# A change to a kernel

A Trainium2 kernel in raw Bass. Each change is traced through the code before it is run; then its result is given, and at the end why.

## The inputs

From the reference program:

~~~python
D_MODEL = 1024
BATCH = 1
SEQ = 256
DEPTH = 2
GRID_W = 64
CTX_LEN = 256
N_MIXERS = 2
HEAD_DIM = 64
NORM_EPS = 1e-6
ATTN_SCALE = HEAD_DIM ** -0.5
A_HEADS = 16
A_KV_HEADS = 4
A_GROUP = A_HEADS // A_KV_HEADS
A_WIDTH = A_HEADS * HEAD_DIM
A_KV_WIDTH = A_KV_HEADS * HEAD_DIM
A_IN = 2 * A_WIDTH + 2 * A_KV_WIDTH
ROPE_THETA = 10000.0
ROPE_AXIS_DIM = HEAD_DIM // 2
ROPE_HALF = ROPE_AXIS_DIM // 2
Q_BLOCK = 128
B_HEADS = 16
B_WIDTH = B_HEADS * HEAD_DIM
B_IN = 4 * B_WIDTH
WIN_R = 8
WIN_C = 16
N_A_LAYERS = (DEPTH + N_MIXERS - 1) // N_MIXERS
N_B_LAYERS = DEPTH // N_MIXERS
N_HEADS = 16
HEAD_DIM_2 = D_MODEL // N_HEADS
MOBA_BLOCK = 256
MOBA_TOPK = 3
N_BUCKETS = 32
MAX_DISTANCE = 128
D_FF = 2816
N_EXPERTS = 8
TOP_K = 2
D_FF_EXPERT = 3584
N_DENSE = (DEPTH + 1) // 2
N_MOE = DEPTH // 2
RMS_EPS = 1e-6
NEG_BIG = -1e30
_drawn_inputs = setup_inputs
def setup_inputs(seed=0):
    out = dict(first_inputs(seed))
    for name, value in second_inputs(seed + 1).items():
        if name != "x":
            out[name + "_2"] = value
    return out
def setup_inputs(seed=0):
    import zlib
    import numpy as np
    out = dict(_drawn_inputs(seed))
    spreads = {}
    factors = {'norm_g': 8.0,
     'a_q_norm_g': 4.456,
     'a_k_norm_g': 8.0,
     'b_rpb': 34.095,
     'final_norm_2': 7.937}
    for name, (base, spread) in spreads.items():
        noise = np.random.default_rng([zlib.crc32(name.encode()), seed]).standard_normal(out[name].shape)
        drawn = base * np.exp(spread * noise) if base else spread * noise
        out[name] = __import__('jax').numpy.asarray(drawn.astype(out[name].dtype))
    for name, factor in factors.items():
        out[name] = (out[name] * factor).astype(out[name].dtype)
    return out
~~~

## The kernel

This version passes the check below. Parts that the changes do not touch are left out, as marked.

~~~python
from contextlib import ExitStack
import numpy as np
import concourse.bass as bass
from concourse import mybir
ALU = mybir.AluOpType
ACT = mybir.ActivationFunctionType
AX = mybir.AxisListType
F32 = mybir.dt.float32
F32R = mybir.dt.float32r
I32 = mybir.dt.int32
U32 = mybir.dt.uint32
P = 128
D = 1024
CH = D // P
TOK = 256
TT = TOK // P
HEADS, HD = 16, 64
PAIRS = HEADS // 2
KVH = 4
GRID_W = 64
GROWS = TOK // GRID_W
RPB_R, RPB_C = 15, 31
BUCKETS = 32
FF = 2816
EXP, FE = 8, 3584
UW = 2048
NRAW, NSPLIT = 3, 3
# ... lines 28 to 34 stand in the diff
V_NORM, V_BMOD, V_MIX, V_FFN, V_C = 0, 16, 64, 80, 96
NVEC = 112
def shape_constants():
    f = np.float32
# ... lines 39 to 46 left out
    c0 = np.clip(col - 8, 0, GRID_W - 16)[:, None]
    kc = np.arange(GRID_W)[None, :]
    near = np.where((kc >= c0) & (kc < c0 + 16), 0.0, NEG)
# ... lines 50 to 52 left out
    keep = np.concatenate([np.eye(P), near, strict, np.where(strict > 0, 0.0, NEG), causal], 1).astype(f)
# ... lines 54 to 62 left out
def build(nc, A, out, dbg=None, stop=None):
    scratch = nc.dram_tensor("t5_rows", [HEADS, T5W], F32, kind="Internal").ap()
    a_w_in, a_w_out = A["a_w_in"][0], A["a_w_out"][0]
    b_w_in, b_w_out = A["b_w_in"][0], A["b_w_out"][0]
# ... lines 67 to 81 stand in the diff
    columns("qkv0", w_qkv[0])
    columns("o0", w_o[0])
    at["ff"] = len(units)
    ff_at = {}
    def ff_unit(kind, j):
        ff_at[kind, j] = len(units)
        if kind == 2:
            units.append((ff2[j * 256:(j + 1) * 256, :].rearrange("(c p) n -> p c n", p=P), 2))
        else:
            w = ff1 if kind == 1 else ff3
            units.append((w[:, j * 256:(j + 1) * 256].rearrange("(c p) n -> p c n", p=P), 8))
# ... lines 93 to 98 left out
    columns("qkv1", w_qkv[1])
    columns("o1", w_o[1])
    NS = len(units)
    blocks_of = {"a_in": [4] * 5, "a_out": [4] * 2, "b_in": [4] * 8, "b_out": [2] * 2, "qkv0": [4, 4, 4, 4, 2, 2],
                 "o0": [2] * 2, "qkv1": [4, 4, 4, 4, 2, 2], "o1": [2] * 2}
# ... lines 104 to 115 stand in the diff
                for kind, who in ((1, "act"), (3, "dve")):
                    group_engine.append(who)
                    used_by[ff_at[kind, j]] = ("group_product_ready", len(group_engine))
                single += 1
                used_by[ff_at[2, j]] = ("w_used", single)
            continue
# ... lines 122 to 130 stand in the diff
    top = ExitStack()
    with top:
        semaphores = {}
        def sem(name):
            if name not in semaphores:
                semaphores[name] = top.enter_context(nc.semaphore(name))
            return semaphores[name]
        def sb(name, shape, dt=F32, ctx=top):
            return ctx.enter_context(nc.sbuf_tensor(name, shape, dt))
        bank = [top.enter_context(nc.psum_tensor(f"bank{i}", [P, 512], F32)) for i in range(8)]
# ... lines 141 to 143 left out
        xs = sb("xs", [P, 2 * TT, D])
# ... lines 145 to 147 left out
        eye = ident[:, 0:P]
# ... lines 149 to 154 left out
        gate_b = sb("gate_b", [P, 2, D])
# ... lines 156 to 163 left out
        work = sb("work", [P, 4, 512], F32, ahead)
        mod = sb("mod", [P, 2, 2 * CH, 2], F32, ahead)
# ... lines 166 to 175 left out
        z_a = sb("z_a", [P, CH, 2 * TOK], F32, lay_a)
# ... lines 177 to 179 left out
        gate_row = sb("gate_row", [4, D], F32, lay_a)
# ... lines 181 to 185 left out
        v_b = sb("v_b", [P, 2 * TT, D], F32, lay_b)
# ... lines 187 to 192 left out
        v_2 = sb("v_2", [P, TT, D], F32, lay_2)
# ... lines 194 to 209 left out
        y_e = sb("y_e", [P, D])
# ... lines 211 to 240 left out
        def x_done_in(name):
            return emptied["dve"], emptied_by(group_at[name] + sum(blocks_of[name]) - 1)[1]
        def wait_used(eng, m):
            name, n = used_by[m]
            eng.wait_ge(sem(name), n)
# ... lines 246 to 248 left out
        hi_ready, lo_ready, w_used = sem("w_hi_ready"), sem("w_lo_ready"), sem("w_used")
# ... lines 250 to 252 left out
        product = sem("group_product_ready")
        emptied = {"act": sem("bank_emptied_act"), "dve": sem("bank_emptied_dve")}
        def attention_plan():
            plans = {}
            ua = []
            for p in range(PAIRS):
                for t in range(TT):
                    for par in range(2):
                        ua.append((2 * p + par, [(t, t * P, 0, 2 * TOK, 0)], p))
            for p in range(PAIRS):
                for par in range(2):
                    ua.append((2 * p + par, [(t, TOK + t * P, TOK, TOK, t * TOK) for t in range(TT)], PAIRS + p))
# ... lines 265 to 293 left out
        for role in ("gated", "out_hi", "out_lo"):
            signals[role] = {st: plans[st][-1][2] + 1 for st in "absm"}
        stage_sem = {role: sem(role) for role in signals}
# ... lines 297 to 305 stand in the diff
            u = plans[st]
            return {i: u[i][2] for i in range(len(u)) if i + 1 == len(u) or u[i + 1][2] != u[i][2]}
        def group_starts(st):
# ... lines 309 to 313 left out
        def _(sp):
            def load_unit(n):
                ap, a = units[n]
# ... lines 317 to 319 left out
            def load_near_bias():
                rpb = A["b_rpb"].tensor
                for h in range(HEADS):
                    if h >= 2:
                        sp.wait_ge(sem("b_bias_used"), 4 * (h // 2 - 1) + 3 + h % 2)
                    for t in range(TT):
                        for half in range(2):
                            r = 2 * t + 1 - half
                            src = bass.AP(rpb, h * RPB_R * RPB_C + (7 - r) * RPB_C + 15 - (GRID_W - 1),
                                          [[1, GRID_W], [RPB_C, GROWS], [1, GRID_W]])
                            dst = bias_r[half * GRID_W:(half + 1) * GRID_W, h % 2, t, :]
                            sp.dma_start(dst.rearrange("p (r c) -> p r c", r=GROWS), src)\
                              .then_inc(sem(f"near_bias_landed_{h % 2}"), 16)
            def load_t5_bias():
                sp.wait_ge(sem("t5_rows_stored"), 16)
                for h in range(HEADS):
                    if h >= 2:
                        sp.wait_ge(sem("m_bias_used"), h - 1)
                    for t, c0, n in ((0, 0, P), (1, P, TOK)):
                        src = bass.AP(scratch.tensor, h * T5W + P * (1 - t), [[1, P], [1, n]])
                        sp.dma_start(bias_t[:, h % 2, c0:c0 + n], src).then_inc(sem(f"t5_bias_landed_{h % 2}"), 16)
            for n in range(NS):
                if (done("a") and n == at["b_in"] + 2) or (done("b") and n == at["qkv0"] + 2):
                    break
                if n == at["b_out"] + 3:
                    wait_used(sp, last_unit["b_in"])
                    load_near_bias()
                if n == at["o1"] + 3:
                    wait_used(sp, last_unit["qkv1"])
                    load_t5_bias()
                load_unit(n)
            if stop:
                sp.wait_ge(sem({"a": "a_x_done", "b": "b_x_done", "f": "bank_emptied_dve"}[stop]), {"a": 8, "b": 4, "f": x_done_in("o1")[1]}[stop])
# ... lines 353 to 355 left out
            def load_expert_unit(v, n, kind, j, half, e):
                if kind == 2:
                    src = A["e_w2_2"][0, e, j * 512:(j + 1) * 512, half * 512:(half + 1) * 512]
                else:
                    src = A["e_w1_2" if kind == 1 else "e_w3_2"][0, e, half * 512:(half + 1) * 512, j * 512:(j + 1) * 512]
                src = src.rearrange("a (c p) n -> p (a c) n", p=P) if len(src.shape) == 3 else src.rearrange("(c p) n -> p c n", p=P)
                sp.wait_ge(x_raw_free, v * NV + n + 1)
                sp.dma_start(ring6(raw, raw_x, n, 4), src).then_inc(x_landed[n % 6], 16)
# ... lines 364 to 385 left out
        def _(act):
            state = {"split": 0}
            def load(dst, src, name, n=16):
                act.dma_start(dst, src).then_inc(sem(name), n)
            vec = work[:, 0, 0:P]
            rows = [(V_NORM, A["norm_g"].rearrange("l (c p) -> (l c) p", p=P)),
# ... lines 392 to 396 left out
            for r0, src in rows:
                load(vec[r0:r0 + src.shape[0], :], src, "vectors_landed")
            load(ident[:], A["keep"], "constants_landed")
            load(work[:, 1, 0:4 * HD], A["once"], "constants_landed")
            load(work[0:BUCKETS, 2, 0:T5W], A["onehot"], "t5_landed")
            load(work[0:BUCKETS, 3, 0:HEADS], A["rel_bias_2"], "t5_landed")
# ... lines 403 to 407 left out
            for w in range(2):
                load(gate_b[:, w, :], bass.AP(A["b_mod"].tensor, 2 * D, [[0, P], [1, D]]), "gate_bias_landed")
            def split(upto):
                while state["split"] < min(upto, NS):
                    m = state["split"]
                    act.wait_ge(landed[m % NRAW], 16 * (m // NRAW + 1))
                    if m >= NSPLIT:
                        wait_used(act, m - NSPLIT)
                    nc.scalar.activation(w_hi[:, m % NSPLIT, :], raw[:, m % NRAW, :], ACT.Copy).then_inc(hi_ready, 1)
                    state["split"] += 1
# ... lines 418 to 422 left out
            nc.scalar.activation(silu_c[:].rearrange("p c w -> p w c"),
                                 vec_t[:, V_C:V_C + 2 * CH].rearrange("p (w c) -> p w c", w=2),
                                 ACT.Silu).then_inc(sem("silu_c_ready"), 1)
# ... lines 426 to 432 stand in the diff
                    act.wait_ge(sem("gate_spread"), 4)
                nc.scalar.activation(mod_row_of(cb), mod_bank(l, cb)[0:4, :], ACT.Copy).then_inc(sem("mod_row_ready"), 1)
            for cb in range(6):
                split(at["mod0"] + 2 * cb + 4)
                keep_mod_row(0, cb)
            def norm(st, tiles, x_done, read_before):
# ... lines 439 to 447 left out
                for c in range(CH):
                    act.wait_ge(*reached(st, "h_full", c + 1))
                    nc.scalar.activation(h_hi[:, c, 0:tiles * P], work[:, c % 2, 0:tiles * P], ACT.Copy).then_inc(stage_sem["h_hi"], 1)
# ... lines 451 to 457 stand in the diff
                        evac(cb, i, bank[g % 4]).then_inc(emptied["act"], 1)
                    if after:
                        after(cb)
            def attention(st):
# ... lines 462 to 472 stand in the diff
                        if st != "s" and i >= 3:
                            act.wait_ge(*reached(st, "prob_turned", i - 2))
                        if st == "s":
# ... lines 476 to 479 left out
                            a = work[:, i % 2, 0:w]
# ... lines 481 to 485 left out
                        else:
                            act.wait_ge(*reached(st, "negmax", i + 1))
                            for j, (t, q0, k0, nk, c0) in enumerate(segs):
                                last = nc.scalar.activation(prob[:, i % 3, c0:c0 + nk], s[:, c0:c0 + nk], ACT.Exp,
# ... lines 490 to 497 left out
                    if 0 <= u < n:
# ... lines 499 to 502 left out
                        nc.scalar.activation(prob_t[:, u % 2, 0:w], bank[T_BANK[u % 2]][:, 0:w], ACT.Copy)\
# ... lines 504 to 510 left out
            def evac_a(cb, i, b):
                if cb < 3:
                    j = 4 * cb + i
                    if j >= 3:
                        act.wait_ge(sem("a_qk_normed"), j - 2)
                    if cb < 2:
                        return nc.scalar.activation(prob[:, j % 3, :], b[:], ACT.Copy)
                    nc.scalar.activation(v_a[:, i, :], b[:, 256:512], ACT.Copy)
# ... lines 519 to 529 stand in the diff
                        else:
                            last = nc.scalar.activation(k_a[:, :, cols], src, ACT.Copy)
                        last.then_inc(sem("a_qk_kept"), 1)
            def gated_slot(p):
                return work[:, 2 + p % 2, 0:TOK]
            def out_hi(p, ring):
                return ring[:, p % PAIRS, p // PAIRS * TOK:(p // PAIRS + 1) * TOK]
            linear("a_in", 5, [4] * 5, evac_a, turn_a)
            attention("a")
            split(at["a_out"] + 4)
            split(at["b_in"] + 2)
            if done("a"):
                return
            norm("n1", 4, (sem("a_x_done"), 8), last_unit["a_out"])
# ... lines 544 to 555 left out
            linear("b_in", 8, [4] * 8, evac_b)
            attention("b")
            split(at["b_out"] + 4)
            split(at["qkv0"] + 2)
# ... lines 560 to 567 left out
            def evac_qkv(flip):
                def evac(cb, i, b):
                    c = cb % 2 * 4 + i
                    if cb < 2:
                        src = flipped(b) if flip else b[:, 0:TOK].rearrange("p (t n) -> p t n", t=TT)
                        return nc.scalar.activation(q_2[:, c, :].rearrange("p (t n) -> p t n", t=TT), src,
# ... lines 574 to 578 left out
            norm("n2", 2, (sem("f1_x_done"), 2), last_unit["b_out"])
            linear("qkv0", 6, [4, 4, 4, 4, 2, 2], evac_qkv(False))
            attention("s")
            split(at["o0"] + 4)
            split(at["ff"] + 2)
            norm("n3", 2, x_done_in("o0"), last_unit["o0"])
            g0 = group_at["ff"]
            for j in range(HF):
                split(ff_at[1, j] + 3)
# ... lines 588 to 591 left out
                split(ff_at[3, j] + 3)
# ... lines 593 to 596 left out
                split(ff_at[1, min(j + 1, HF - 1)] + 2)
            split(at["qkv1"] + 2)
            norm("n4", 2, (sem("ff_x_done"), 4), last_unit["ff"])
            linear("qkv1", 6, [4, 4, 4, 4, 2, 2], evac_qkv(True))
            split(NS - 1)
            attention("m")
            split(NS)
# ... lines 604 to 614 left out
            act.wait_ge(*x_done_in("o1"))
# ... lines 616 to 673 left out
        def _(dve):
            state = {"split": 0}
# ... lines 676 to 680 left out
            def split(upto):
                while state["split"] < min(upto, NS):
                    m = state["split"]
                    dve.wait_ge(hi_ready, m + 1)
                    nc.vector.tensor_tensor(w_lo[:, m % NSPLIT, :], raw[:, m % NRAW, :],
                                            w_hi[:, m % NSPLIT, :].bitcast(F32), ALU.subtract).then_inc(lo_ready, 1)
                    state["split"] += 1
# ... lines 688 to 694 left out
            for w in range(2):
                for t in range(TT):
                    cos = work[:, 1, t * HD:(t + 1) * HD]
                    sin = work[:, 1, (TT + t) * HD:(TT + t + 1) * HD]
# ... lines 699 to 708 left out
            def add_mod_bias(l, cb):
                dve.wait_ge(sem("mod_turned"), 4 * l + cb + 1)
                b = vec_t[:, V_BMOD + 24 * l + 4 * cb:V_BMOD + 24 * l + 4 * cb + 4]
                nc.vector.tensor_tensor(mod[:, l, 4 * cb:4 * cb + 4, :], mod_bank(l, cb)[:, 0:8].rearrange("p (c w) -> p c w", w=2),
                                        b.unsqueeze(2).broadcast_to([P, 4, 2]), ALU.add).then_inc(sem("mod_ready"), 1)
            def gains(l):
                dve.wait_ge(sem("mod_ready"), 4 * l + 4)
                for w in range(2):
                    last = nc.vector.scalar_tensor_tensor(gain[:, l, :, w], mod[:, l, CH:2 * CH, w], 1.0,
# ... lines 718 to 720 left out
            for cb in range(6):
                split(at["mod0"] + 2 * cb + 4)
                if cb < 4:
                    add_mod_bias(0, cb)
            gains(0)
            def roots(st, tiles):
                dve.wait_ge(*reached(st, "squares", tiles))
                v, r = stat[:, 4:4 + tiles], stat[:, 8:8 + tiles]
                nc.vector.tensor_scalar(v, stat[:, 0:tiles], 1.0 / D, EPS, ALU.mult, ALU.add).then_inc(stage_sem["mean"], 1)
                dve.wait_ge(*reached(st, "root", 1))
                return r
            def norm(st, tiles, scale, shift, read_before):
                r = roots(st, tiles)
                for t in range(tiles):
                    nc.vector.tensor_scalar(diag[:, t, :], eye, r[:, t:t + 1], None, ALU.mult).then_inc(stage_sem["diag"], 1)
# ... lines 736 to 738 left out
                def rest(c):
                    dve.wait_ge(*reached(st, "h_hi", c + 1))
                    dve.wait_ge(*reached(st, "h_full", c + 1))
                    nc.vector.tensor_tensor(h_lo[:, c, 0:width], work[:, c % 2, 0:width],
                                            h_hi[:, c, 0:width].bitcast(F32), ALU.subtract).then_inc(stage_sem["h_lo"], 1)
                for c in range(CH):
# ... lines 745 to 747 left out
                    for w in range(tiles // TT):
                        cols = slice(w * TOK, (w + 1) * TOK)
                        if shift:
                            last = nc.vector.tensor_scalar(work[:, c % 2, cols], bank[4 + c % 4][:, cols], scale(c, w),
                                                           shift(c, w), ALU.mult, ALU.add)
                        else:
                            last = nc.vector.tensor_scalar(work[:, c % 2, cols], bank[4 + c % 4][:, cols], scale(c, w),
# ... lines 755 to 759 left out
            def add_gates(n0, n1):
                for n in range(n0, n1):
                    dve.wait_ge(sem("gate_spread"), n + 1)
                    if n < 4:
                        dve.wait_ge(sem("gate_bias_landed"), 32)
                    else:
                        dve.wait_ge(sem("gate_bias_1_landed"), 16)
                    g = gate_b[:, n // 2 % 2, n % 2 * 512:(n % 2 + 1) * 512]
                    nc.vector.tensor_tensor(g, bank[4 + n % 4][:], g, ALU.add).then_inc(sem("gate_ready"), 1)
            def attention(st, gate, read_before):
                plan, lag = plans[st], LAG[st]
# ... lines 771 to 781 stand in the diff
                        dve.wait_ge(*reached(st, "scores", i + 1))
                        if st == "s":
                            w = T5W
                            a = work[:, i % 2, 0:w]
# ... lines 786 to 802 left out
                        else:
# ... lines 804 to 815 left out
                            for j, (t, q0, k0, nk, c0) in enumerate(segs):
                                last = nc.vector.tensor_reduce(negmax[:, i % 4, j:j + 1], s[:, c0:c0 + nk], AX.X, ALU.max, negate=True)
                            last.then_inc(stage_sem["negmax"], 1)
                    u = i - 1
                    if st != "s" and 0 <= u < n:
# ... lines 821 to 823 left out
                        for j, (t, q0, k0, nk, c0) in enumerate(segs):
                            pr = prob[:, u % 3, c0:c0 + nk]
# ... lines 826 to 828 left out
                    if u in ends:
# ... lines 830 to 834 left out
                        b = bank[O_BANK[p % 2]]
                        o = work[:, 2 + p % 2, 0:TOK]
# ... lines 837 to 842 left out
                    if u in ends:
                        p = ends[u]
                        dst = h_lo[:, p % PAIRS, p // PAIRS * TOK:(p // PAIRS + 1) * TOK]
# ... lines 846 to 848 left out
                        nc.vector.tensor_tensor(dst, work[:, 2 + p % 2, 0:TOK], hi.bitcast(F32), ALU.subtract)\
                          .then_inc(stage_sem["out_lo"], 1)
            def residual(name, st, tiles, gates):
                g0 = group_at[name]
                for cb in range(2):
                    split(at[name] + 2 * cb + 4)
                    cols = slice(cb * 512, (cb + 1) * 512)
                    for t in range(tiles):
                        g = g0 + cb * tiles + t
                        dve.wait_ge(product, g + 1)
                        x = xs[:, t, cols]
                        if gates:
                            tmp = work[:, g % 2, :]
                            if g - g0 >= 2:
                                dve.wait_ge(sem(st + "_x_done"), g - g0 - 1)
                            ins = nc.vector.tensor_tensor(tmp, bank[g % 4][:], gate_b[:, gates(t), cols], ALU.mult)
# ... lines 865 to 867 left out
                        else:
                            ins = nc.vector.tensor_tensor(x, x, bank[g % 4][:], ALU.add)
                            ins.then_inc(emptied["dve"], 1)
# ... lines 871 to 880 stand in the diff
                for tt in range(4):
                    j = 4 * cb + tt
                    sq, qn = prob_t[:, 0, 0:w], work[:, 0, 0:w]
                    src = prob[:, j % 3, 0:w]
                    dst = work[:, 2 + j % 2, :]
                    dve.wait_ge(emptied["act"], group_at["a_in"] + j + 1)
                    if j:
                        dve.wait_ge(sem("a_qk_done"), j)
                    then(nc.vector.tensor_tensor(sq, src, src, ALU.mult), "a_qk_square")
                    ss, v, r = stat[:, 0:heads], stat[:, 8:8 + heads], qk_root[:, 0:heads]
                    per_head = lambda ap: ap.rearrange("p (h d) -> p h d", d=HD)
                    then(nc.vector.tensor_reduce(ss, per_head(sq), AX.X, ALU.add), "a_qk_sum")
                    nc.vector.tensor_scalar(v, ss, 1.0 / HD, EPS, ALU.mult, ALU.add).then_inc(sem("a_qk_mean"), 1)
                    dve.wait_ge(sem("a_qk_root"), j + 1)
                    ins = nc.vector.tensor_tensor(per_head(qn), per_head(src), r.unsqueeze(2).broadcast_to([P, heads, HD]), ALU.mult)
                    ins.then_inc(sem("a_qk_normed"), 1)
                    dve.wait_ge(sem("a_qk_normed"), j + 1)
                    if j >= 2:
                        dve.wait_ge(sem("a_qk_turned"), j - 1)
                    outs = [per_head(dst)] if cb < 2 else [dst.rearrange("p (h u d) -> p h u d", u=2, d=HD)[:, :, u, :] for u in range(2)]
                    kind = 0 if cb < 2 else 1
                    if tt < TT:
                        dve.wait_ge(sem("rope_ready"), 1)
                        t1, t2 = prob_t[:, 0, 0:w], work[:, 1, 0:w]
                        by_head = lambda ap: ap.unsqueeze(1).broadcast_to([P, heads, HD])
# ... lines 906 to 915 left out
                        for o in outs:
                            ins = nc.vector.tensor_tensor(o, per_head(t1), per_head(t2), ALU.add)
                    else:
# ... lines 919 to 928 stand in the diff
            dve.wait_ge(sem("gate_ready"), 4)
            residual("a_out", "a", 4, lambda t: t // TT)
            if done("a"):
                return
            norm("n1", 4, lambda c, w: gain[:, 1, c, w:w + 1], lambda c, w: mod[:, 1, c, w:w + 1], last_unit["a_out"])
            add_gates(4, 6)
            for cb in range(8):
                split(at["b_in"] + 2 * cb + 4)
# ... lines 937 to 939 left out
            dve.wait_ge(emptied["act"], emptied_by(group_at["b_in"] + 31)[1])
            attention("b", gate_bx, last_unit["b_in"])
            dve.wait_ge(sem("gate_ready"), 6)
            residual("b_out", "b", 2, lambda t: 0)
# ... lines 944 to 951 left out
            norm("n2", 2, lambda c, w: vec_t[:, V_MIX + c:V_MIX + c + 1], None, last_unit["b_out"])
            for cb in range(6):
                split(at["qkv0"] + 2 * cb + 4)
            attention("s", None, last_unit["qkv0"])
            residual("o0", "o0", 2, None)
            norm("n3", 2, lambda c, w: vec_t[:, V_FFN + c:V_FFN + c + 1], None, last_unit["o0"])
            g0 = group_at["ff"]
            for j in range(HF):
                split(ff_at[1, j] + 3)
                split(ff_at[3, j] + 3)
# ... lines 962 to 974 left out
                split(ff_at[1, min(j + 1, HF - 1)] + 2)
            split(at["qkv1"] + 2)
            wait_used(dve, last_unit["ff"])
# ... lines 978 to 982 left out
            norm("n4", 2, lambda c, w: vec_t[:, V_MIX + CH + c:V_MIX + CH + c + 1], None, last_unit["ff"])
            for cb in range(6):
                split(at["qkv1"] + 2 * cb + 4)
# ... lines 986 to 988 left out
            split(NS - 1)
            attention("m", unflip_copy, last_unit["qkv1"])
            split(NS)
# ... lines 992 to 994 left out
            residual("o1", "o1", 2, None)
            if done("f"):
                return
            dve.wait_ge(*x_done_in("o1"))
# ... lines 999 to 1076 left out
            def gathered(n):
                for b in range(2):
                    dve.wait_ge(sem("xe_hi_ready"), 2 * n + b - 1)
                    cols = slice(4 * b, 4 * b + 4)
                    nc.vector.tensor_tensor(xe_lo[:, cols, :].rearrange("p c s -> p (c s)"), bank[6 + b][:],
                                            xe_hi[:, cols, :].rearrange("p c s -> p (c s)").bitcast(F32), ALU.subtract)\
# ... lines 1083 to 1123 left out
        def _(pool):
# ... lines 1125 to 1138 left out
            pool.dma_start(gate_b[:, 0, :], bass.AP(A["b_mod"].tensor, 5 * D, [[0, P], [1, D]])).then_inc(sem("gate_bias_1_landed"), 16)
            pool.dma_start(gate_b[:, 1, :], bass.AP(A["final_norm_g"].tensor, 0, [[0, P], [1, D]]))\
# ... lines 1141 to 1161 left out
            pool.dma_start(gate_b[:, 0, :], bass.AP(A["ffn_norm_2"].tensor, D, [[0, P], [1, D]])).then_inc(sem("ffn_gain_landed"), 16)
            pool.dma_start(gate_b[:, 1, :], bass.AP(A["final_norm_2"].tensor, 0, [[0, P], [1, D]])).then_inc(sem("last_gain_landed"), 16)
# ... lines 1164 to 1168 left out
        def _(pe):
# ... lines 1170 to 1172 left out
                return nc.tensor.matmul(out_, a_lo, b_hi, start=False, stop=stop)
            pe.wait_ge(sem("vectors_landed"), 96)
            pe.wait_ge(sem("constants_landed"), 32)
            nc.tensor.transpose(bank[6][:, 0:NVEC], work[0:NVEC, 0, 0:P], eye[0:NVEC, 0:NVEC]).then_inc(sem("vec_turned"), 1)
# ... lines 1177 to 1184 stand in the diff
                if half == 0 and l == 1 and cb:
                    if cb < 5:
                        pe.wait_ge(sem("mod_ready"), 4 + cb)
                    else:
                        pe.wait_ge(sem("mod_row_ready"), 6 + cb)
                hi, lo = unit_view(w_hi, m, 4), unit_view(w_lo, m, 4)
                for c in range(4):
                    k = 4 * half + c
                    nc.tensor.matmul(mod_bank(l, cb)[0:4, :], c_parts[:, k, :], hi[:, c, :], start=(k == 0), stop=False)
                    ins = nc.tensor.matmul(mod_bank(l, cb)[0:4, :], c_parts[:, k, :], lo[:, c, :], start=False, stop=(k == CH - 1))
                ins.then_inc(w_used, 1)
            def turn_mod(l, cb):
                pe.wait_ge(sem("mod_row_ready"), 6 * l + cb + 1)
                for i in range(4):
                    ins = nc.tensor.matmul(mod_bank(l, cb)[:, 2 * i:2 * i + 2], mod_row_of(cb)[:, i * P:(i + 1) * P], spread[:, ::P],
                                           start=True, stop=True)
# ... lines 1201 to 1210 stand in the diff
                pe.wait_ge(*reached(st, "diag", tiles))
                for c in range(CH):
                    if c >= 4:
                        pe.wait_ge(*reached(st, "h_lo", c - 3))
# ... lines 1215 to 1218 left out
                pe.wait_ge(*reached(st, "h_lo", CH))
            def linear(name, blocks, forms, after=None):
                g = group_at[name]
# ... lines 1222 to 1228 stand in the diff
                            if half == 0 and g + i >= 4:
                                who, n = emptied_by(g + i - 4)
                                pe.wait_ge(emptied[who], n)
                            b = bank[(g + i) % 4]
                            for c in range(4):
                                k = 4 * half + c
                                first_, last_ = half == 0 and c == 0, half == 1 and c == 3
                                if f[0] == "rows":
                                    cols = slice(f[1] * P, (f[1] + 1) * P)
                                    ins = three(b[:], h_hi[:, k, cols], h_lo[:, k, cols], hi[:, c, :], lo[:, c, :], first_, last_)
                                else:
                                    cols = slice(f[1] * P, (f[1] + 1) * P)
                                    ins = three(b[:, 0:f[2]], hi[:, c, cols], lo[:, c, cols], h_hi[:, k, 0:f[2]], h_lo[:, k, 0:f[2]],
                                                first_, last_)
                            if half:
                                ins.then_inc(product, 1)
                        if not half:
                            ins.then_inc(w_used, 1)
                    g += len(form)
                    if after:
                        after(cb)
            def attention(st):
                plan, lag = plans[st], LAG[st]
                starts, n = group_starts(st), len(plan)
                for i in range(n + lag + 1):
                    if i < n:
                        h, segs, _ = plan[i]
                        par = h % 2 * HD
                        ring = len(S_BANK[st])
# ... lines 1258 to 1262 left out
                        b = bank[S_BANK[st][i % len(S_BANK[st])]]
                        for t, q0, k0, nk, c0 in segs:
                            last = nc.tensor.matmul(b[:, c0:c0 + nk], query_operand(st, h, q0),
# ... lines 1266 to 1268 left out
                    if 0 <= u < n:
# ... lines 1270 to 1273 left out
                        for k in range(w // P):
                            last = nc.tensor.transpose(bank[T_BANK[u % 2]][:, k * P:(k + 1) * P], prob[:, u % 3, k * P:(k + 1) * P], eye)
                        last.then_inc(stage_sem["prob_turned"], 1)
                    u = i - lag - 1
                    if 0 <= u < n:
# ... lines 1279 to 1283 left out
                        b = bank[O_BANK[p % 2]]
                        for t, q0, k0, nk, c0 in segs:
                            for k in range(nk // P):
                                last = nc.tensor.matmul(b[par:par + HD, t * P:(t + 1) * P], value_operand(st, h, k0 // P + k),
# ... lines 1288 to 1300 stand in the diff
                    nc.tensor.matmul(bank[4 + (n0 + half) % 4][:], spread[:, w * P:(w + 1) * P], gate_row[:, half * 512:(half + 1) * 512],
                                     start=True, stop=True).then_inc(sem("gate_spread"), 1)
            rows = lambda n: [("rows", t) for t in range(n)]
# ... lines 1304 to 1324 stand in the diff
            if done("a"):
                return
            norm("n1", 4)
            spread_gates(0, 4)
            linear("b_in", 8, lambda cb: cols(TOK) if cb < 2 or cb >= 6 else cols(2 * TOK) if cb < 4 else rows(4))
            pe.wait_ge(emptied["act"], emptied_by(group_at["b_in"] + 31)[1])
            attention("b")
            linear("b_out", 2, lambda cb: rows(2))
# ... lines 1333 to 1335 left out
            linear("qkv0", 6, lambda cb: cols(TOK) if cb < 4 else rows(2))
            pe.wait_ge(emptied["act"], emptied_by(group_at["qkv0"] + 19)[1])
            attention("s")
            linear("o0", 2, lambda cb: rows(2))
            norm("n3", 2)
            g0 = group_at["ff"]
            def ff_out(j):
# ... lines 1343 to 1346 left out
                for t in range(TT):
                    for half in range(2):
                        for c in range(2):
                            tok = slice(c * TOK + t * P, c * TOK + (t + 1) * P)
                            n = slice(half * 512, (half + 1) * 512)
                            ins = three(bank[4 + 2 * t + half][:], hid_hi[:, j % 2, tok], hid_lo[:, j % 2, tok], hi[:, c, n], lo[:, c, n],
                                        j == 0 and c == 0, j == HF - 1 and c == 1)
                ins.then_inc(w_used, 1)
            for j in range(HF):
                for kind in (1, 3):
# ... lines 1357 to 1362 left out
                    for i in range(2):
                        for c in range(CH):
                            f = slice(i * P, (i + 1) * P)
# ... lines 1366 to 1372 left out
            linear("qkv1", 6, lambda cb: cols(TOK) if cb < 4 else rows(2))
            pe.wait_ge(emptied["act"], emptied_by(group_at["qkv1"] + 19)[1])
            attention("m")
            linear("o1", 2, lambda cb: rows(2))
            if done("f"):
                return
            pe.wait_ge(product, len(group_engine))
            pe.wait_ge(*x_done_in("o1"))
# ... lines 1381 to 1384 left out
            for t in range(TT):
                if t:
                    pe.wait_ge(sem("logits"), t)
                for half in range(2):
                    if t:
                        pe.wait_ge(sem("n5_turned_kept"), half + 1)
                    for c in range(4):
                        k = 4 * half + c
                        ins = nc.tensor.transpose(bank[6 + half][:, c * P:(c + 1) * P], xs[:, TT + t, k * P:(k + 1) * P], eye)
# ... lines 1394 to 1415 left out
            def expert_unit(v, n, kind, j, half):
                pe.wait_ge(x_raw_free, v * NV + n + 7)
                hi, lo = ring6(w_hi, w_hi_x, n, 4), ring6(w_lo, w_lo_x, n, 4)
                for c in range(4):
                    if kind == 2:
                        a = slice(c * P, (c + 1) * P)
# ... lines 1422 to 1433 left out
            def visit(v, last):
                def turn(j):
                    pe.wait_ge(sem("act_f_ready"), v * NJ + j + 1)
                    for c in range(4):
                        ins = nc.tensor.transpose(bank[2][:, c * P:(c + 1) * P], act_f[:, c * P:(c + 1) * P], eye)
                    ins.then_inc(sem("x_turned"), 1)
                for n, kind, j, half in visit_steps(last):
                    if kind == 1 and half == 0 and j:
                        pe.wait_ge(sem("act_s_ready"), v * NJ + j)
                    if kind == 3 and half == 0 and j:
# ... lines 1444 to 1446 left out
                        if j == 2:
                            pe.wait_ge(sem("pick_g_ready"), v + 1)
                            for t in range(TT):
                                ins = nc.tensor.transpose(bank[3][:, t * P:(t + 1) * P], pick_g[:, t, :], eye)
# ... lines 1451 to 1473 left out
INPUTS = ["x", "c", "ctx", "c_ctx", "norm_g", "w_mod", "b_mod", "a_w_in", "a_q_norm_g", "a_k_norm_g", "a_w_out", "b_w_in",
# ... lines 1475 to 1477 left out
def kernel(**inputs):
# ... lines 1479 to 1483 left out
    A = {k: nc.dram_tensor("in_" + k, a.shape, mybir.dt.from_np(a.dtype), kind="ExternalInput").ap() for k, a in arrays.items()}
    out = nc.dram_tensor("out_0", (1, TOK, D), F32, kind="ExternalOutput").ap()
    build(nc, A, out, stop=STOP)
    r = run_bass_kernel_spmd(nc, [{"in_" + k: a for k, a in arrays.items()}], core_ids=[0])
    return r.results[0]["out_0"]
~~~

## The check

Each version is built for the chip and then run in the instruction-level simulator with its race detector on. The run must end, and the outputs must be finite and agree with the reference within bounds. A version can fail by a data race, a semaphore race, a deadlock, NaN or inf, wrong values, a read of memory that it has not written, or a refusal by the build. The simulator fills memory that was never written with NaN and refuses most reads of bytes that still belong to an earlier tile. The race detector takes semaphore waits and drains, with what follows from them, as order. Queue order serves between TensorE's matmuls and transposes, except in the row-tile case below; on another engine it does not order a compute instruction's write after an earlier compute instruction's read, whatever the distance. It also counts as data races, when nothing orders them, two engines on one PSUM bank and 32-partition quadrant, reads included; two matmuls from different row tiles of one tiling mode into one bank and quadrant; and two Pool instructions in which different Q7 cores both read or both write the same 16 partitions, the cores being counted from each operand's start partition. A wait on an engine's compute instruction covers its earlier compute instructions. Most reads of SBUF or PSUM bytes last written under another tensor's name are refused, padding included.

## Change 1, to the kernel above

~~~diff
--- before.py
+++ after.py
@@ -28,7 +28,6 @@
 NEG = -1e30
 EPS = 1e-6
 T5W = 384
-MOD_UNITS = 12
 HF = FF // 256
 MAXOVER = 3
 UV = 42
@@ -67,15 +66,19 @@
     w_mod, w_qkv, w_o = A["w_mod"], A["w_qkv_2"], A["w_o_2"]
     ff1, ff3, ff2 = A["w1_2"][0], A["w3_2"][0], A["w2_2"][0]
     router = A["router_2"][0]
-    units, at = [], {}
-    def columns(name, w):
-        at[name] = len(units)
-        for c0 in range(0, w.shape[1], 512):
-            for r0 in range(0, D, 512):
-                units.append((w[r0:r0 + 512, c0:c0 + 512].rearrange("(c p) n -> p c n", p=P), 4))
+    units, at, unit_at = [], {}, {}
+    def columns(name, w, blocks=None):
+        at.setdefault(name, len(units))
+        for cb in blocks or range(w.shape[1] // 512):
+            for half in range(2):
+                unit_at[name, cb, half] = len(units)
+                rows, cols = slice(half * 512, half * 512 + 512), slice(cb * 512, cb * 512 + 512)
+                units.append((w[rows, cols].rearrange("(c p) n -> p c n", p=P), 4))
     columns("mod0", w_mod[0])
-    columns("a_in", a_w_in)
-    columns("mod1", w_mod[1])
+    mod_after = [[0], [1], [2], [3], [4, 5]]
+    for cb in range(5):
+        columns("a_in", a_w_in, [cb])
+        columns("mod1", w_mod[1], mod_after[cb])
     columns("a_out", a_w_out)
     columns("b_in", b_w_in)
     columns("b_out", b_w_out)
@@ -104,12 +107,15 @@
     group_engine, group_at = [], {}
     used_by = [None] * NS
     single = 0
-    for name in ("mod0", "a_in", "mod1", "a_out", "b_in", "b_out", "qkv0", "o0", "ff", "qkv1", "o1"):
+    for name in ("mod0", "a_in", "a_out", "b_in", "b_out", "qkv0", "o0", "ff", "qkv1", "o1"):
         group_at[name] = len(group_engine)
-        if name in ("mod0", "mod1"):
-            for n in range(MOD_UNITS):
-                single += 1
-                used_by[at[name] + n] = ("w_used", single)
+        def mod_used(name, cb):
+            for half in range(2):
+                used_by[unit_at[name, cb, half]] = ("w_used", len([u for u in used_by if u and u[0] == "w_used"]) + 1)
+        if name == "mod0":
+            for cb in range(6):
+                mod_used(name, cb)
+            single = 12
             continue
         if name == "ff":
             for j in range(HF):
@@ -122,9 +128,13 @@
         for cb, n in enumerate(blocks_of[name]):
             single += 1
             group_engine += ["dve" if name[1:] in ("_out", "0", "1") else "act"] * n
-            used_by[at[name] + 2 * cb] = ("w_used", single)
-            used_by[at[name] + 2 * cb + 1] = ("group_product_ready", len(group_engine))
-    last_unit = {k: at[k] + 2 * len(v) - 1 for k, v in blocks_of.items()}
+            used_by[unit_at[name, cb, 0]] = ("w_used", single)
+            used_by[unit_at[name, cb, 1]] = ("group_product_ready", len(group_engine))
+            if name == "a_in":
+                for c in mod_after[cb]:
+                    mod_used("mod1", c)
+                    single += 2
+    last_unit = {k: unit_at[k, len(v) - 1, 1] for k, v in blocks_of.items()}
     last_unit["ff"] = ff_at[2, HF - 1]
     def emptied_by(g):
         return group_engine[g], group_engine[:g + 1].count(group_engine[g])
@@ -297,9 +307,9 @@
         def reached(st, role, n):
             stages = list(signals[role])
             return stage_sem[role], sum(signals[role][s] for s in stages[:stages.index(st)]) + n
-        S_BANK, T_BANK, O_BANK = {"a": [4, 5, 6], "b": [4, 5, 6, 3], "s": [4, 5, 6, 3], "m": [4, 5, 6, 3]}, [7, 0], [1, 2]
+        S_BANK, T_BANK, O_BANK = {"a": [4, 5, 6, 3], "b": [4, 5, 6, 3], "s": [4, 5, 6, 3], "m": [4, 5, 6, 3]}, [7, 0], [1, 2]
         def mod_bank(l, cb):
-            return bank[3 if l else 2 + cb % 2]
+            return bank[7 if l else 2 + cb % 2]
         def mod_row_of(cb):
             return mod_row[:] if cb < 4 else gate_row[:, (cb - 4) * 512:(cb - 3) * 512]
         def group_ends(st):
@@ -426,7 +436,7 @@
             act.wait_ge(sem("silu_c_ready"), 1)
             nc.scalar.activation(c_parts[:, :, 0:2], silu_c[:], ACT.Copy).then_inc(sem("c_hi_ready"), 1)
             def keep_mod_row(l, cb):
-                wait_used(act, at[f"mod{l}"] + 2 * cb + 1)
+                wait_used(act, unit_at[f"mod{l}", cb, 1])
                 if cb < 4 and l + cb:
                     act.wait_ge(sem("mod_turned"), 4 * l + cb)
                 if cb >= 4 and l:
@@ -451,7 +461,7 @@
             def linear(name, blocks, per_block, evac, after=None):
                 g0 = group_at[name]
                 for cb in range(blocks):
-                    split(at[name] + 2 * cb + 4)
+                    split(unit_at[name, cb, 1] + 3)
                     for i in range(per_block[cb]):
                         g = g0 + sum(per_block[:cb]) + i
                         act.wait_ge(product, g + 1)
@@ -462,11 +472,6 @@
                 plan, lag = plans[st], LAG[st]
                 ends, n = group_ends(st), len(plan)
                 for i in range(n + lag + 3):
-                    if st == "a":
-                        if i % 4 == 2:
-                            split(at["mod1"] + i // 4 + 3)
-                        if i % 8 == 0 and 8 <= i <= 48:
-                            keep_mod_row(1, i // 8 - 1)
                     if i < n:
                         h, segs, _ = plan[i]
                         s = bank[S_BANK[st][i % len(S_BANK[st])]]
@@ -519,11 +524,15 @@
                     return nc.scalar.activation(prob[:, j % 3, 0:256], b[:, 0:256], ACT.Copy)
                 return nc.scalar.activation(z_a[:, (cb - 3) * 4 + i, :], b[:], ACT.Silu)
             def turn_a(cb):
+                for c in mod_after[cb]:
+                    for half in range(2):
+                        split(unit_at["mod1", c, half] + 3)
+                    keep_mod_row(1, c)
                 if 1 <= cb <= 3:
                     for tt in range(4):
                         j = 4 * (cb - 1) + tt
                         act.wait_ge(sem("a_qk_turned"), j + 1)
-                        src = bank[4 + j % 4][:].rearrange("p (c t) -> p c t", c=4)
+                        src = bank[4 + j % 3][:].rearrange("p (c t) -> p c t", c=4)
                         cols = slice(tt * P, (tt + 1) * P)
                         if cb - 1 < 2:
                             last = nc.scalar.activation(q_a[:, (cb - 1) * 4:cb * 4, cols], src, ACT.Copy, scale=HD ** -0.5)
@@ -771,11 +780,6 @@
                 ends, n = group_ends(st), len(plan)
                 wait_used(dve, read_before)
                 for i in range(n + lag + 4):
-                    if st == "a":
-                        if i % 4 == 2:
-                            split(at["mod1"] + i // 4 + 3)
-                        if i % 8 == 2 and 10 <= i <= 34:
-                            add_mod_bias(1, i // 8 - 1)
                     if i < n:
                         h, segs, _ = plan[i]
                         s = bank[S_BANK[st][i % len(S_BANK[st])]]
@@ -871,10 +875,14 @@
                             continue
                         ins.then_inc(sem(st + "_x_done"), 1)
             norm("n0", 4, lambda c, w: gain[:, 0, c, w:w + 1], lambda c, w: mod[:, 0, c, w:w + 1], None)
-            split(at["a_in"] + 2)
+            add_gates(0, 4)
             for cb in range(5):
-                split(at["a_in"] + 2 * cb + 4)
+                split(unit_at["a_in", cb, 1] + 3)
+                ahead_to = unit_at["a_in", cb + 1, 1] + 1 if cb < 4 else at["a_out"] + 2
                 if cb >= 3:
+                    split(ahead_to)
+                    if cb == 3:
+                        add_mod_bias(1, cb)
                     continue
                 heads = 8 if cb < 2 else 4
                 w = heads * HD
@@ -919,10 +927,11 @@
                         for o in outs:
                             ins = nc.vector.tensor_tensor(o, per_head(qn), qk_g[:, kind, :].unsqueeze(1).broadcast_to([P, heads, HD]), ALU.mult)
                     ins.then_inc(sem("a_qk_done"), 1)
+                    split(min(state["split"] + 1, ahead_to))
+                add_mod_bias(1, cb)
             def gate_a(p, b, o):
                 w = p // PAIRS
                 return nc.vector.tensor_tensor(o, b[:, 0:TOK], z_a[:, p % PAIRS, w * TOK:(w + 1) * TOK], ALU.mult)
-            add_gates(0, 4)
             dve.wait_ge(emptied["act"], group_at["a_out"])
             attention("a", gate_a, last_unit["a_in"])
             gains(1)
@@ -1177,8 +1186,8 @@
             pe.wait_ge(sem("t5_landed"), 32)
             nc.tensor.matmul(bank[7][0:HEADS, 0:T5W], work[0:BUCKETS, 3, 0:HEADS], work[0:BUCKETS, 2, 0:T5W],
                              start=True, stop=True).then_inc(sem("t5_rows"), 1)
-            def mod_unit(l, n):
-                m, cb, half = at[f"mod{l}"] + n, n // 2, n % 2
+            def mod_unit(l, cb, half):
+                m = unit_at[f"mod{l}", cb, half]
                 pe.wait_ge(lo_ready, m + 1)
                 if half == 0 and l == 0 and cb >= 2:
                     pe.wait_ge(sem("mod_ready"), cb - 1)
@@ -1201,10 +1210,11 @@
                 ins.then_inc(sem("mod_turned"), 1)
             pe.wait_ge(sem("c_parts_ready"), 1)
             pe.wait_ge(sem("spread_landed"), 16)
-            for n in range(MOD_UNITS):
-                mod_unit(0, n)
-                if n % 2 == 0 and 2 <= n <= 8:
-                    turn_mod(0, n // 2 - 1)
+            for cb in range(6):
+                mod_unit(0, cb, 0)
+                if 1 <= cb <= 4:
+                    turn_mod(0, cb - 1)
+                mod_unit(0, cb, 1)
             pe.wait_ge(sem("t5_copied"), 1)
             pe.wait_ge(sem("mod_row_ready"), 6)
             def norm(st, tiles):
@@ -1222,7 +1232,7 @@
                 for cb in range(blocks):
                     form = forms(cb)
                     for half in range(2):
-                        m = at[name] + 2 * cb + half
+                        m = unit_at[name, cb, half]
                         pe.wait_ge(lo_ready, m + 1)
                         hi, lo = unit_view(w_hi, m, 4), unit_view(w_lo, m, 4)
                         for i, f in enumerate(form):
@@ -1288,13 +1298,6 @@
                                                         prob_t[:, u % 2, c0 + k * P:c0 + (k + 1) * P],
                                                         start=(k == 0), stop=(k == nk // P - 1))
                         last.then_inc(stage_sem["mixed"], 1)
-                    if st == "a":
-                        if i % 4 == 3 and i // 4 < MOD_UNITS:
-                            mod_unit(1, i // 4)
-                        if i % 8 == 1 and 9 <= i <= 33:
-                            turn_mod(1, i // 8 - 1)
-                if st == "a":
-                    pe.wait_ge(sem("mod_row_ready"), 12)
                 pe.wait_ge(*reached(st, "out_lo", max(group_ends(st).values()) + 1))
             def spread_gates(w, n0):
                 for half in range(2):
@@ -1304,21 +1307,29 @@
             cols = lambda n: [("cols", i, n) for i in range(4)]
             norm("n0", 4)
             def turn_a(cb):
+                for c in mod_after[cb]:
+                    for half in range(2):
+                        mod_unit(1, c, half)
+                turn_qk(cb)
+                if cb < 4:
+                    turn_mod(1, cb)
+            def turn_qk(cb):
                 if not 1 <= cb <= 3:
                     return
                 for tt in range(4):
                     j = 4 * (cb - 1) + tt
                     pe.wait_ge(sem("a_qk_done"), j + 1)
-                    if j >= 4:
-                        pe.wait_ge(sem("a_qk_kept"), j - 3)
+                    if j >= 3:
+                        pe.wait_ge(sem("a_qk_kept"), j - 2)
                     for k in range(4):
-                        last = nc.tensor.transpose(bank[4 + j % 4][:, k * P:(k + 1) * P], work[:, 2 + j % 2, k * P:(k + 1) * P], eye)
+                        last = nc.tensor.transpose(bank[4 + j % 3][:, k * P:(k + 1) * P], work[:, 2 + j % 2, k * P:(k + 1) * P], eye)
                     last.then_inc(sem("a_qk_turned"), 1)
-            linear("a_in", 5, lambda cb: rows(4) if cb < 3 else cols(2 * TOK), turn_a)
-            pe.wait_ge(sem("a_qk_kept"), 12)
             spread_gates(0, 0)
             spread_gates(1, 2)
             pe.wait_ge(sem("gate_ready"), 4)
+            linear("a_in", 5, lambda cb: rows(4) if cb < 3 else cols(2 * TOK), turn_a)
+            pe.wait_ge(sem("a_qk_kept"), 12)
+            pe.wait_ge(sem("mod_row_ready"), 12)
             pe.wait_ge(emptied["act"], group_at["a_out"])
             attention("a")
             linear("a_out", 2, lambda cb: rows(4))
~~~

### Trace

1. The diff, hunk by hunk.
- `MOD_UNITS` goes.
- `columns` takes `blocks` and fills `unit_at`. The `mod1` units are interleaved with `a_in` through `mod_after = [[0],[1],[2],[3],[4,5]]`.
- `used_by` and `single` are recounted for that order, and `last_unit` uses `unit_at`.
- `S_BANK["a"]` gains bank 3, and `mod_bank(1, cb)` moves from bank 3 to bank 7.
- ACT: `keep_mod_row` and `linear` index through `unit_at`. The mod work leaves `attention("a")` and enters ACT `turn_a`. The qk bank becomes `4 + j % 3`.
- DVE: the mod work leaves `attention("a")`. `add_gates(0, 4)` moves before the `a_in` loop. Splits go one per `tt`, and `add_mod_bias(1, cb)` follows the `tt` loop.
- PE: `mod_unit` takes `(l, cb, half)`, the mod0 loop is rewritten, and mod work leaves attention. PE `turn_a` runs mod units, then `turn_qk`, then `turn_mod`. The gate spread moves before `a_in`, and a `mod_row_ready` 12 wait follows `a_in`.

2. Unit numbers. mod0 is 0..11, a_in block 0 is 12,13, and mod1 column 0 is 14,15. Then come a_in 1: 16,17; mod1 1: 18,19; a_in 2: 20,21; mod1 2: 22,23; a_in 3: 24,25; mod1 3: 26,27; a_in 4: 28,29; mod1 4 and 5: 30..33; and a_out from 34. `at["a_in"]` stays 12 by `setdefault`.

3. Do the `w_used` targets match PE's increments? mod0 takes 1..12, and `single = 12`. Block 0 gives unit 12 the value 13. `mod_used` counts 13 entries and gives 14 and 15, and `single` becomes 15. Block 1 gives unit 16 the value 16. In the last block unit 28 gets 25, units 30..33 get 26..29, and `single` is 29. PE increments in the same order: half 0 of a block, then the mod units in `after(cb)`. The counts agree.

4. mod0 on PE. The old loop turned `n // 2 - 1` at n = 2, 4, 6, 8, after half 0 of cb 1..4. The new loop does `mod_unit(0, cb, 0)`, then `turn_mod(0, cb - 1)` for cb 1..4, then half 1. The sequence is the same.

5. Gate spread moved early. It writes banks 4,5 and 6,7. Is anyone still reading them? `norm` on PE ends with `pe.wait_ge(*reached(st, "h_lo", CH))`. DVE's `h_lo` instructions follow its reads of banks 4..7 through the `h_full` waits, so those reads are ordered. `gate_row` was written by ACT before `pe.wait_ge(sem("mod_row_ready"), 6)`. DVE `add_gates(0, 4)` waits `gate_spread` 1..4, and PE then waits `gate_ready` 4 before `linear`. This cannot block, because DVE reaches `add_gates` straight after its norm. It also frees bank 7 before the first `mod_unit(1, 0, 0)`.

6. The removed DVE `split(at["a_in"] + 2)`. The mod0 loop had already reached `split(0 + 10 + 4)` = 14, which is the same bound, so nothing is lost.

7. Block 0 on the three engines. ACT `split(13 + 3)` covers units up to 15, the last needing unit 12 used. PE runs units 12 and 13 into banks 0..3 and raises `group_product_ready` to 4. ACT evacuates j = 0..2; j = 3 waits `a_qk_normed` 1, which DVE gives in its j = 0 trip. DVE then does `split(min(16 + 1, 18))`, needing `hi_ready` 17. ACT gives that in `turn_a(0)` with `split(17)`, whose unit 16 needs product 4. That closes. ACT `split(18)` needs unit 14 used; PE's `mod_unit(1, 0, 0)` has unit 14's lo part from DVE's `split(16)`. That closes too.

8. PE continues: `turn_a(0)` runs `mod_unit(1, 0, 0)` and `(1, 0, 1)`. `turn_qk(0)` returns at `if not 1 <= cb <= 3`. `turn_mod(1, 0)` waits `mod_row_ready` 7, met by ACT's `keep_mod_row(1, 0)` (which waits `w_used` 15 and `mod_turned` 4), and then raises `mod_turned` to 5.

9. PE block 1 needs lo parts of 16 and 17. DVE splits 16 after j = 0 and 17 after j = 1, so `lo_ready` reaches 18. Banks 0..3 are emptied by ACT's block 0 evacuations. The block's products therefore finish and PE enters `turn_a(1)`.

10. What does `turn_a(1)` on PE ask first? It calls `mod_unit(1, 1, 0)` before `turn_qk(1)`. That has m = 18 and `pe.wait_ge(lo_ready, 19)`, and then, under `if half == 0 and l == 1 and cb`, `pe.wait_ge(sem("mod_ready"), 4 + cb)`, which is 5. Of `mod_ready`, mod0 gives 4 increments, and the fifth is DVE's `add_mod_bias(1, 0)`. In the DVE code that call stands after the whole `tt` loop of cb = 0.

11. Can DVE finish that `tt` loop? At j = 2 it meets `if j >= 2: dve.wait_ge(sem("a_qk_turned"), j - 1)`, that is ≥ 1. The only printed increment of `a_qk_turned` is in PE `turn_qk`, whose first call that gets past its return is `turn_qk(1)`. That call stands behind `mod_unit(1, 1, 0)` and `(1, 1, 1)`. Could unit 18 at least be split? DVE's bound in cb = 0 is `ahead_to = unit_at["a_in", 1, 1] + 1` = 18, so unit 18 is split only in cb = 1, and `lo_ready` stays at 18. PE therefore stops on `lo_ready` 19 and would stop next on `mod_ready` 5.

12. The cycle: PE before `turn_qk(1)` waits for DVE work placed after j = 3. DVE at j = 2 waits for PE's turn of j = 0, inside `turn_qk(1)`. ACT cannot break it: it increments neither `lo_ready` nor `a_qk_turned`, and `keep_mod_row(1, 1)` waits on unit 19. Before the change PE went straight from block 1 to the transposes, with no mod wait between. The order is fixed per engine, so every schedule reaches it.

13. The remaining places. Bank 7 for mod1: `turn_mod` waits for the row copy, the next `mod_unit` for `mod_ready`, and column 5 for `mod_row_ready` 11, so reuse is ordered. `gate_row` overwritten for l = 1 waits `gate_spread` 4, already reached. The qk ring of three: j = 3 reuses bank 4 after `a_qk_kept` 1, which matches `j - 2`. Bank 3 in attention "a" starts after all `a_in` groups are emptied.

14. Weighing. Nothing printed before PE block 1 is unordered. The PE/DVE cycle at j = 2 of block 0 is certain and is met early in `a_in`. The forecast is a deadlock, with PE held at `lo_ready` 19 (behind it `mod_ready` 5) and DVE at `a_qk_turned` 1.

Verdict before the run: it deadlocks (chance of passing: 3 in 100).

### Result

The version deadlocked.

~~~text
DeadlockException: Deadlock detected!
simulate(): machine quiescent with 16 timeline(s) still parked — deadlock:
  core 0 I-1289: parked on SemWait { wait: SyncWait { sync_type: semaphore, id: 161, ant_name: Some("a_qk_normed"), wait_mode: sem_ge_imm, wait_value: Some(4), wait_reg: None }, receive_overhead_ns: 8 }
  core 0 I-3653: parked on SemWait { wait: SyncWait { sync_type: semaphore, id: 162, ant_name: Some("a_qk_turned"), wait_mode: sem_ge_imm, wait_value: Some(1), wait_reg: None }, receive_overhead_ns: 7 }
  core 0 I-6430: parked on SemWait { wait: SyncWait { sync_type: semaphore, id: 198, ant_name: Some("a_qk_mean"), wait_mode: sem_ge_imm, wait_value: Some(4), wait_reg: None }, receive_overhead_ns: 35 }
[cut]
~~~

## Trying a fix

Step 12 found this cycle: `a_qk_turned` 1 is DVE at j = 2. `a_qk_normed` 4 is ACT at j = 6; `a_qk_mean` 4 likely belongs to Pool; the rest is cut. PE must turn qk first, and ACT must keep qk before its mod splits, else `a_qk_kept` 1 blocks PE.

~~~diff
--- before.py
+++ after.py
@@ -525,8 +525,4 @@
                 return nc.scalar.activation(z_a[:, (cb - 3) * 4 + i, :], b[:], ACT.Silu)
             def turn_a(cb):
-                for c in mod_after[cb]:
-                    for half in range(2):
-                        split(unit_at["mod1", c, half] + 3)
-                    keep_mod_row(1, c)
                 if 1 <= cb <= 3:
                     for tt in range(4):
@@ -540,4 +536,8 @@
                             last = nc.scalar.activation(k_a[:, :, cols], src, ACT.Copy)
                         last.then_inc(sem("a_qk_kept"), 1)
+                for c in mod_after[cb]:
+                    for half in range(2):
+                        split(unit_at["mod1", c, half] + 3)
+                    keep_mod_row(1, c)
             def gated_slot(p):
                 return work[:, 2 + p % 2, 0:TOK]
@@ -1308,8 +1308,8 @@
             norm("n0", 4)
             def turn_a(cb):
+                turn_qk(cb)
                 for c in mod_after[cb]:
                     for half in range(2):
                         mod_unit(1, c, half)
-                turn_qk(cb)
                 if cb < 4:
                     turn_mod(1, cb)
~~~

PE can now raise `a_qk_turned` 1 to 3 with banks 4 to 6, and ACT keeps j = 0 before any split that needs a mod unit, so the fourth turn proceeds. DVE gives `mod_ready` 5 and splits unit 18. Tracing blocks 1 to 4 closes every wait, including `mod_row_ready` 11 and `ahead_to` 36. Unit order and the `w_used` counts stay as they were. The left-out lines remain a risk, chiefly a race on bank 7 or reused bytes. Chance of passing: 83 in 100.

The patched version passed the check.

The run confirms that both moves together end the deadlock in the simulator; neither was run alone, nor the patched version on a chip. It cures the cycle. It gives up column 1 to 3 mod matmuls as PE work before the transposes. "PE must turn qk first" is too strong: more `dst` slots could serve. "before any split that needs a mod unit" is false: `split(18)` needs unit 14. Pool was a guess at left-out lines.

## Why change 1 failed

The deciding rule comes from the code: PE runs its queue in order, so a wait placed ahead of `turn_qk(1)` may ask DVE only for what it issues before it needs a freed slot. The destination `work[:, 2 + j % 2, :]` has two slots. Before the change, PE went from block 1 straight to the transposes. A chip would hang too: the Trainium skill's page Debugging Trainium Hangs names unsatisfiable semaphore waits as a cause.

The trace in hindsight. Steps 10 to 12 decided it, and they hold. The result confirms DVE's wait directly. ACT's parked wait fits three completed increments; the trace did not place ACT there, but step 12 rightly held that ACT cannot break the cycle. PE's two values are not in the printed part of the message and rest on the code. The later checks in step 13 concern mostly code that the failing run did not reach: of them, by the code, only column 0 of mod1 in bank 7, with its row copy and its turn, came before the stop. The patched version keeps those bank and `gate_row` waits and passes, which settles them for the checker. Step 11 spoke of printed increments only, so a left-out increment of `a_qk_turned` was an open point; the message closes it.

To carry over. When work is inserted on one engine ahead of the step that frees a ring slot, count how many slots the producer can fill before it must wait for a freed one. Check that whatever the inserted work needs from that producer is issued before that wait.
